# A change to a kernel

A Trainium2 kernel in Tile. Each change is traced through the code before it is run; then its result is given, and at the end why.

## The inputs

From the reference program:

~~~python
D_MODEL = 1024
BATCH = 1
SEQ = 256
DEPTH = 2
MEM_LEN = 256
DA_HEADS = 8
DA_HEAD_DIM = 64
DA_V_DIM = 2 * DA_HEAD_DIM
DA_WIDTH = DA_HEADS * DA_V_DIM
QK_WIDTH = DA_HEADS * 2 * DA_HEAD_DIM
LAMBDA_INIT_SCALE = 0.1
CONV_WIDTH = 512
CONV_K = 3
MEM_HEADS = 4
MEM_HEAD_DIM = 128
MEM_WIDTH = MEM_HEADS * MEM_HEAD_DIM
N_BRANCH = 3
ROPE_THETA = 10000.0
Q_BLOCK = 128
N_EXPERTS = 16
N_GROUPS = 4
EXPERTS_PER_GROUP = N_EXPERTS // N_GROUPS
TOP_K = 2
D_FF_EXPERT = 512
EXPERT_BLOCK = 128
LN_EPS = 1e-5
RMS_EPS = 1e-5
DEEPNORM_ALPHA = (2 * DEPTH) ** 0.25
DEEPNORM_BETA = (8 * DEPTH) ** -0.25
IN_SIZES = (QK_WIDTH, QK_WIDTH, DA_WIDTH, CONV_WIDTH, CONV_WIDTH, CONV_WIDTH, MEM_WIDTH, N_BRANCH * D_MODEL)
IN_COLS = sum(IN_SIZES)
IN_SPLITS = tuple(sum(IN_SIZES[:i + 1]) for i in range(len(IN_SIZES) - 1))
kernel_name = 'hybrid_diffattn_shortconv_memxattn_grouped_moe'
~~~

The reference program's inputs, by name, type and shape:

~~~text
x: float32 [1, 256, 1024]
mem: float32 [1, 256, 1024]
positions: int32 [1, 256]
w_in: float32 [2, 1024, 8192]
lambda_q1: float32 [2, 64]
lambda_k1: float32 [2, 64]
lambda_q2: float32 [2, 64]
lambda_k2: float32 [2, 64]
diff_subln_g: float32 [2, 128]
conv_w: float32 [2, 3, 512]
w_mem_kv: float32 [2, 1024, 1024]
w_br_attn: float32 [2, 1024, 1024]
w_br_conv: float32 [2, 512, 1024]
w_br_mem: float32 [2, 512, 1024]
w_out: float32 [2, 1024, 1024]
ln1_g: float32 [2, 1024]
ln1_b: float32 [2, 1024]
ln2_g: float32 [2, 1024]
ln2_b: float32 [2, 1024]
w_router: float32 [1024, 16]
router_bias: float32 [16]
w_exp_gate: float32 [2, 16, 1024, 512]
w_exp_up: float32 [2, 16, 1024, 512]
w_exp_down: float32 [2, 16, 512, 1024]
~~~

## The kernel

This version passes the check below.

~~~python
import math
from contextlib import ExitStack, nullcontext
import numpy as np
import concourse.bass as bass
import concourse.tile as tile
from concourse import mybir
from concourse.bass import ds
from concourse._compat import with_exitstack
F32 = mybir.dt.float32
F32R = mybir.dt.float32r
BF = mybir.dt.bfloat16
I32 = mybir.dt.int32
AF = mybir.ActivationFunctionType
OP = mybir.AluOpType
AX = mybir.AxisListType
PE = mybir.EngineType.PE
D = 1024
S = 256
DEPTH = 2
H = 8
KD = D // 128
E = 16
EG = 4
CAP = 64
FF = 512
ALPHA = (2 * DEPTH) ** 0.25
EPS = 1e-5
NEG = -1.0e30
LAM = [0.8 - 0.6 * math.exp(-0.3 * l) for l in range(DEPTH)]
TWO_PI = 2.0 * math.pi
C1 = 6.28125
C2 = float(np.float32(math.floor((TWO_PI - C1) * 2 ** 20) / 2 ** 20))
C3 = float(np.float32(TWO_PI - C1 - C2))
MAGIC = 12582912.0
REV = (0, 0, 0, 1)
WARM = 20
WARM2 = 0
FILL = 20700
NU = 5
BETWEEN = 3
AHEAD = 8
MORE = 3
STEADY = 9
HL_BUFS = 6
S_BUFS = 12
X_BUFS = 3
L_BUFS = 15
@with_exitstack
def trunk(ctx: ExitStack, tc: tile.TileContext, x, mem, positions, w_in, lq1, lk1, lq2, lk2, subln, conv_w,
          w_kv, w_ba, w_bc, w_bm, w_out, ln1_g, ln1_b, ln2_g, ln2_b, w_router, r_bias, w_eg, w_eu, w_ed,
          cst, out):
    nc = tc.nc
    const = ctx.enter_context(tc.tile_pool(name="const", bufs=1))
    sb = ctx.enter_context(tc.tile_pool(name="sb", bufs=1))
    ps = ctx.enter_context(tc.tile_pool(name="ps", bufs=1, space=bass.MemoryType.PSUM))
    ctx.enter_context(tc.manual_schedule(engines={PE}))
    def bank(shape, tag="g", dtype=F32):
        return ps.tile(shape, dtype, name="ps_" + tag, tag=tag, bufs=4)
    def big(shape, dtype, name):
        return sb.tile(shape, dtype, name=name, tag="L", bufs=L_BUFS)
    def small(shape, dtype, name):
        return sb.tile(shape, dtype, name=name, tag="S", bufs=S_BUFS)
    def other(shape, dtype, name):
        return sb.tile(shape, dtype, name=name, tag="X", bufs=X_BUFS)
    def row_bcast(src, n):
        return bass.AP(tensor=src.tensor, offset=src.offset, ap=[[0, 128], [1, n]])
    def ws(w, c0):
        return [((slice(0, 8),), w[:, c0:c0 + 256].rearrange("(k p) n -> p k n", p=128))], (8, 256)
    def mv(w, r0, c0):
        return [((slice(0, 4),), w[r0:r0 + 512, c0:c0 + 512].rearrange("(k p) n -> p k n", p=128))], (4, 512)
    def proj_tiles(w, p):
        return [([((slice(0, 4),), w[2 * p + i].rearrange("(p k) n -> p k n", p=128)[:, h * 4:h * 4 + 4, :])], (4, 512))
                for h in range(2) for i in range(2)]
    def down_tiles(w, p):
        return [([((slice(0, 2),), w[2 * p + i].rearrange("(p k) n -> p k n", p=128)[:, h * 2:h * 2 + 2, :])], (2, 1024))
                for h in range(2) for i in range(2)]
    def rows(w, r0):
        return [((slice(0, 2),), w[r0:r0 + 256, :].rearrange("(k p) n -> p k n", p=128))], (2, 1024)
    plan = []
    def plan_mem(l):
        plan.extend([ws(w_kv[l], 0), ws(w_kv[l], 256), mv(w_kv[l], 0, 512), mv(w_kv[l], 512, 512)])
    for l in range(DEPTH):
        wi = w_in[l]
        plan_mem(l)
        for p in range(4):
            plan += [ws(wi, p * 256), ws(wi, 1024 + p * 256)]
            if p % 2 == 0:
                c = 2048 + (p // 2) * 512
                plan += [mv(wi, 0, c), mv(wi, 512, c)]
        plan += [ws(wi, 4608), ws(wi, 4864)]
        for j in range(2):
            plan += [ws(wi, 4096 + j * 256), ws(wi, 3584 + j * 256), ws(wi, 3072 + j * 256)]
        for j in range(4):
            c = j * 256
            plan += [ws(wi, 5120 + i * 1024 + c) for i in range(3)]
            if 0 < j < 3:
                plan.append(rows(w_out[l], c - 256))
            plan.append(ws(w_ba[l], c))
            plan.append(([((slice(0, 4),), w_bc[l][:, c:c + 256].rearrange("(k p) n -> p k n", p=128)),
                          ((slice(4, 8),), w_bm[l][:, c:c + 256].rearrange("(k p) n -> p k n", p=128))],
                         (8, 256)))
        plan += [rows(w_out[l], 512), rows(w_out[l], 768)]
        plan += proj_tiles(w_eg[l], 0) + proj_tiles(w_eu[l], 0)
        for p in range(E // 2):
            if p + 1 < E // 2:
                plan += proj_tiles(w_eg[l], p + 1)
            plan += down_tiles(w_ed[l], p)
            if p + 1 < E // 2:
                plan += proj_tiles(w_eu[l], p + 1)
    raws = {}
    state = {"fetched": 0, "taken": 0, "ahead": AHEAD}
    def fetch():
        i = state["fetched"]
        if i >= len(plan):
            return
        state["fetched"] = i + 1
        parts, (a, b) = plan[i][:2]
        t = sb.tile([128, a, b], F32, name="raw", tag="L", bufs=L_BUFS)
        for (sl,), src in parts:
            nc.sync.dma_start(t[:, sl, :], src)
        raws[i] = t
    def ahead(n=None):
        if n is not None:
            state["ahead"] = n
        while state["fetched"] < min(len(plan), state["taken"] + state["ahead"]):
            fetch()
    def after(ins):
        return tc.issue_after(ins.ins) if ins is not None else nullcontext()
    halves, ready = [], []
    def pump(n=1):
        while n > 0:
            if not halves:
                i = state["taken"]
                if i == len(plan):
                    return
                state["taken"] = i + 1
                raw = raws.pop(i)
                a, b = plan[i][1]
                for h in range(2):
                    if (a, b) == (8, 256):
                        halves.append((raw[:, :, h * 128:(h + 1) * 128], [128, 8, 128]))
                    else:
                        halves.append((raw[:, h * (a // 2):(h + 1) * (a // 2), :], [128, a // 2, b]))
            src, shape = halves.pop(0)
            hi = sb.tile(shape, F32R, name="hi", tag="hi", bufs=HL_BUFS)
            lo = sb.tile(shape, F32R, name="lo", tag="lo", bufs=HL_BUFS)
            with after(state.get("act")):
                nc.scalar.activation(hi, src, AF.Copy)
            with after(state.get("dve")):
                nc.vector.tensor_tensor(lo, src, hi.bitcast(F32), op=OP.subtract)
            ready.append((hi, lo))
            n -= 1
            if not halves:
                ahead()
    def whole():
        assert not halves and not ready
        i = state["taken"]
        state["taken"] = i + 1
        ahead()
        return raws.pop(i)
    def use():
        if not ready:
            pump()
        return ready.pop(0)
    def take():
        return use(), use()
    def split(hi, lo, src, scale=None):
        if scale is None:
            return (nc.scalar.activation(hi, src, AF.Copy),
                    nc.vector.tensor_tensor(lo, src, hi.bitcast(F32), op=OP.subtract))
        nc.scalar.activation(hi, src, AF.Copy, scale=scale)
        nc.vector.scalar_tensor_tensor(lo, src, scale, hi.bitcast(F32), op0=OP.mult, op1=OP.subtract)
    mm = nc.tensor.matmul
    def ws_block(dst, w, act, k0=0, n=8):
        (wh, wl), (ah, al) = w, act
        for k in range(n):
            mm(dst, wh[:, k0 + k, :], ah[:, k, :], start=(k == 0), stop=False)
            mm(dst, wh[:, k0 + k, :], al[:, k, :], start=False, stop=False)
        for k in range(n):
            mm(dst, wl[:, k0 + k, :], ah[:, k, :], start=False, stop=(k == n - 1))
    ones = const.tile([128, 128], F32, name="ones")
    jp = const.tile([128, 128], I32, name="jp")
    nc.gpsimd.iota(jp, pattern=[[1, 128]], base=0, channel_multiplier=-1)
    mts = {}
    def load_mem(l, eng):
        mt = big([128, 2, D], F32, "mt")
        for t in range(2):
            eng.dma_start(mt[:, t, :], mem[0, t * 128:(t + 1) * 128, :])
        mts[l] = mt
    load_mem(0, nc.sync)
    fetch()
    fetch()
    xt = big([128, 2, D], F32, "xt")
    for t in range(2):
        nc.sync.dma_start(xt[:, t, :], x[0, t * 128:(t + 1) * 128, :])
    ahead()
    posi = small([128, S], I32, "posi")
    nc.scalar.dma_start(posi, row_bcast(positions[0], S))
    cc = const.tile([128, 2], F32, name="cc")
    nc.scalar.dma_start(cc, cst)
    prow = small([62, 128], F32, "prow")
    r0 = 0
    for a, n in ((subln, DEPTH), (conv_w.rearrange("l i (b p) -> (l i b) p", p=128), 12 * DEPTH),
                 (ln1_g.rearrange("l (k p) -> (l k) p", p=128), KD * DEPTH),
                 (ln1_b.rearrange("l (k p) -> (l k) p", p=128), KD * DEPTH),
                 (lq1, 1), (lk1, 1), (lq2, 1), (lk2, 1)):
        src = a if n > 1 else bass.AP(tensor=a.tensor, offset=a.offset, ap=[[128, 1], [1, 128]])
        nc.gpsimd.dma_start(prow[r0:r0 + n, :], src)
        r0 += n
    wr_raw = small([128, KD, E], F32, "wr_raw")
    nc.gpsimd.dma_start(wr_raw, w_router.rearrange("(k p) e -> p k e", p=128))
    rb = const.tile([128, E], F32, name="rb")
    nc.gpsimd.dma_start(rb, row_bcast(r_bias, E))
    i64 = const.tile([128, CAP], F32, name="i64")
    nc.gpsimd.iota(i64, pattern=[[1, CAP]], base=1, channel_multiplier=0, allow_small_or_imprecise_dtypes=True)
    dec16 = const.tile([128, E], F32, name="dec16")
    nc.gpsimd.iota(dec16, pattern=[[-1, E]], base=E, channel_multiplier=0, allow_small_or_imprecise_dtypes=True)
    ident = const.tile([128, 128], F32, name="ident")
    nc.vector.tensor_scalar(ident, jp, 0.0, None, op0=OP.is_equal)
    identb = const.tile([128, 128], BF, name="identb")
    nc.vector.tensor_copy(identb, ident)
    before = const.tile([128, 128], BF, name="before")
    nc.vector.tensor_scalar(before, jp, 0.0, None, op0=OP.is_gt)
    cmask = const.tile([128, 128], F32, name="cmask")
    nc.vector.tensor_scalar(cmask, jp, 0.0, NEG, op0=OP.is_gt, op1=OP.mult)
    onesb = const.tile([128, 128], BF, name="onesb")
    nc.vector.memset(onesb, 1.0)
    nc.gpsimd.memset(ones, 1.0)
    mhalf = const.tile([128, 4], F32, name="mhalf")
    nc.gpsimd.memset(mhalf, -0.5)
    cmask2 = cmask[:, None, :].to_broadcast([128, 2, 128])
    def transposed(src):
        th, tl = big([128, KD, S], F32R, "th"), big([128, KD, S], F32R, "tl")
        for k in range(0, KD, 2):
            b = bank([128, 2, S])
            for a in range(2):
                for t in range(2):
                    nc.tensor.transpose(b[:, a, t * 128:(t + 1) * 128],
                                        src[:, t, (k + a) * 128:(k + a + 1) * 128], ident)
            state["last"] = split(th[:, k:k + 2, :], tl[:, k:k + 2, :], b)
        return th, tl
    def gain_shift(g, b):
        gb = big([128, 2, D], F32, "gb")
        nc.gpsimd.dma_start(gb[:, 0, :], row_bcast(g, D))
        nc.gpsimd.dma_start(gb[:, 1, :], row_bcast(b, D))
        return gb
    def rsqrt(v):
        nc.gpsimd.tensor_scalar(v, v, EPS, None, op0=OP.add)
        nc.gpsimd.tensor_tensor(v, v, mhalf[:, 0:1], op=OP.pow)
    def residual(xt, acc, st, t):
        sm = sb.tile([128, 2], F32, name="rsum", bufs=2)
        nm, rstd = st[:, 0, t:t + 1], st[:, 1, t:t + 1]
        for c in range(2):
            v = xt[:, t, c * 512:(c + 1) * 512]
            nc.vector.scalar_tensor_tensor(v, v, ALPHA, acc[c], op0=OP.mult, op1=OP.add, accum_out=sm[:, c:c + 1])
        nc.vector.tensor_scalar(nm, sm[:, 0:1], sm[:, 1:2], -1.0 / D, op0=OP.add, op1=OP.mult)
        sq = small([128, D], BF, "sqx")
        nc.scalar.activation(sq, xt[:, t, :], AF.Square, bias=nm, accum_out=rstd)
        nc.gpsimd.tensor_scalar(rstd, rstd, 1.0 / D, EPS, op0=OP.mult, op1=OP.add)
        nc.gpsimd.tensor_tensor(rstd, rstd, mhalf[:, 0:1], op=OP.pow)
    def normalise(dst, src, st, gb, t, step=D):
        nc.vector.scalar_tensor_tensor(dst[:, t, :], src[:, t, :], st[:, 0, t:t + 1], gb[:, 0, :],
                                       op0=OP.add, op1=OP.mult)
        for c in range(0, D, step):
            v, b = dst[:, t, c:c + step], gb[:, 1, c:c + step]
            nc.vector.scalar_tensor_tensor(v, v, st[:, 1, t:t + 1], b, op0=OP.mult, op1=OP.add)
    kv = {}
    def mem_units(l):
        act = mT.pop(l)
        km = [small([128, 2, S], F32, "km") for _ in range(2)]
        vm = [small([128, 512], F32, "vm") for _ in range(2)]
        kv[l] = km, vm
        for j in range(2):
            b = bank([128, 2, S])
            w = take()
            for i in range(2):
                ws_block(b[:, i, :], w[i], act)
                yield 2600
            nc.scalar.activation(km[j], b, AF.Copy)
        yield from mv_units(act, vm)
    def mv_units(act, dsts):
        ah, al = act
        b = [bank([128, 512]) for _ in range(2)]
        for i in range(2):
            w = take()
            for h in range(2):
                wh, wl = w[h]
                for a, ww in ((ah, wh), (al, wh), (ah, wl)):
                    for kk in range(2):
                        k = 4 * i + 2 * h + kk
                        for t in range(2):
                            mm(b[t], a[:, k, t * 128:(t + 1) * 128], ww[:, kk, :],
                               start=(k == 0 and a is ah and ww is wh),
                               stop=(k == KD - 1 and ww is wl))
                yield 2600
        for t in range(2):
            nc.scalar.activation(dsts[t], b[t], AF.Copy)
    mT = {0: transposed(mts.pop(0))}
    state["act"], state["dve"] = state["last"]
    units = mem_units(0)
    for _ in range(NU):
        next(units)
    state["act"] = state["dve"] = None
    xT = transposed(xt)
    for _ in units:
        pass
    posf = small([128, S], F32, "posf")
    nc.vector.tensor_copy(posf, posi)
    ang = small([128, S], F32, "ang")
    nc.vector.tensor_scalar(ang, posf, cc[:, 0:1], None, op0=OP.mult)
    rope = {}
    for name, quarter in (("sin", 0.0), ("cos", 0.25)):
        n = small([128, S], F32, "n")
        nc.vector.tensor_scalar(n, ang, 1.0 / TWO_PI, quarter, op0=OP.mult, op1=OP.add)
        nc.vector.tensor_scalar(n, n, MAGIC, None, op0=OP.add)
        nc.vector.tensor_scalar(n, n, MAGIC, None, op0=OP.subtract)
        r = small([128, S], F32, "r")
        nc.vector.scalar_tensor_tensor(r, n, -C1, ang, op0=OP.mult, op1=OP.add)
        nc.vector.scalar_tensor_tensor(r, n, -C2, r, op0=OP.mult, op1=OP.add)
        nc.vector.scalar_tensor_tensor(r, n, -C3, r, op0=OP.mult, op1=OP.add)
        if quarter:
            nc.vector.tensor_scalar(r, r, math.pi / 2, None, op0=OP.add)
        nc.vector.tensor_scalar(n, r, math.pi, -TWO_PI, op0=OP.is_gt, op1=OP.mult)
        nc.vector.tensor_add(r, r, n)
        nc.vector.tensor_scalar(n, r, -math.pi, TWO_PI, op0=OP.is_lt, op1=OP.mult)
        nc.vector.tensor_add(r, r, n)
        nc.vector.tensor_scalar(r, r, 3.1415925, -3.1415925, op0=OP.min, op1=OP.max)
        tab = const.tile([128, S], F32, name=name)
        if quarter:
            nc.scalar.activation(tab, r, AF.Sin)
        else:
            nc.scalar.activation(tab, r, AF.Sin, scale=cc[:, 1:2])
        rope[name] = tab
    cosb = rope["cos"][:, None, :].to_broadcast([128, 2, S])
    sinb = rope["sin"][:, None, :].to_broadcast([128, 2, S])
    par, wr = {}, []
    def columns():
        b = bank([128, 62])
        nc.tensor.transpose(b, prow, ident[0:62, 0:62])
        pcol = const.tile([128, 62], F32, name="pcol")
        nc.vector.tensor_copy(pcol, b)
        lpr = const.tile([128, 2], F32, name="lpr")
        nc.vector.tensor_mul(lpr, pcol[:, 58:62:2], pcol[:, 59:62:2])
        par["cw"] = pcol[:, 2:26].rearrange("p (l i b) -> p l i b", l=DEPTH, i=3)
        gcol = pcol[:, 26:58].rearrange("p (a l k) -> p a l k", a=2, l=DEPTH)
        wbs = small([128, 2, DEPTH, E], F32, "wbs")
        for l in range(DEPTH):
            wg, wb = const.tile([128, KD, E], F32, name=f"wr{l}"), small([128, KD, E], F32, "wb")
            nc.vector.tensor_mul(wg, wr_raw, gcol[:, 0, l, :, None].to_broadcast([128, KD, E]))
            nc.vector.tensor_mul(wb, wr_raw, gcol[:, 1, l, :, None].to_broadcast([128, KD, E]))
            for i, w in enumerate((wg, wb)):
                nc.vector.tensor_reduce(wbs[:, i, l, :], w.rearrange("p k e -> p e k"), axis=AX.X, op=OP.add)
            wr.append(wg)
        par["subs"] = const.tile([128, DEPTH], F32, name="subs")
        for l in range(DEPTH):
            nc.vector.tensor_scalar(par["subs"][:, l:l + 1], pcol[:, l:l + 1], 1.0 - LAM[l], None, op0=OP.mult)
        return lpr, wbs
    def sums(lpr, wbs):
        lexp = const.tile([128, 2, DEPTH], F32, name="lexp")
        for l in range(DEPTH):
            b = bank([128, 2])
            mm(b, ones[64 * l:64 * l + 64, :], lpr[64 * l:64 * l + 64, :], start=True, stop=True)
            nc.scalar.activation(lexp[:, :, l], b, AF.Exp)
        nlam = par["nlam"] = const.tile([128, DEPTH], F32, name="nlam")
        nc.vector.tensor_sub(nlam, lexp[:, 1, :], lexp[:, 0, :])
        for l in range(DEPTH):
            nc.vector.tensor_scalar(nlam[:, l:l + 1], nlam[:, l:l + 1], -LAM[l], None, op0=OP.add)
        b = bank([128, 2, DEPTH, E])
        mm(b, ones, wbs, start=True, stop=True)
        wsum = par["wsum"] = const.tile([128, DEPTH, E], F32, name="wsum")
        nc.scalar.activation(wsum, b[:, 0], AF.Copy)
        bw = par["bw"] = const.tile([128, DEPTH, E], F32, name="bw")
        nc.vector.tensor_tensor(bw, b[:, 1], rb[:, None, :].to_broadcast([128, DEPTH, E]), op=OP.add)
    def proj(l, xT, qk, vt, br, late2):
        def one():
            b = bank([128, 2, S])
            w = take()
            for i in range(2):
                ws_block(b[:, i, :], w[i], xT)
                yield 2600
            return b
        for p in range(4):
            for nm in ("q", "k"):
                b = yield from one()
                sw = other([128, 2, S], F32, "sw")
                for o in (0, 64):
                    nc.scalar.activation(sw[o:o + 32], b[o + 32:o + 64], AF.Copy)
                    nc.scalar.activation(sw[o + 32:o + 64], b[o:o + 32], AF.Copy)
                r = small([128, 2, S], F32, nm)
                nc.vector.tensor_mul(r, b, cosb)
                nc.vector.tensor_mul(sw, sw, sinb)
                nc.vector.tensor_add(r, r, sw)
                qk[p, nm] = r
            if p % 2 == 0:
                c = (p // 2) * 512
                yield from mv_units(xT, [vt[:, t, c:c + 512] for t in range(2)])
                qk[p // 2, "v"] = True
        qm = [small([128, 2, S], F32, "qm") for _ in range(2)]
        for j in range(2):
            b = yield from one()
            nc.scalar.activation(qm[j], b, AF.Copy)
        br["qm"] = qm
        for j in range(2):
            b = yield from one()
            cu = small([128, 2, S], F32, "cu")
            nc.scalar.activation(cu, b, AF.Copy)
            b = yield from one()
            z = small([128, 2, S], F32, "z")
            nc.vector.tensor_mul(z, b, cu)
            y = small([128, 2, S], F32, "y")
            for i in range(2):
                c = [par["cw"][:, l, tap, 2 * j + i:2 * j + i + 1] for tap in range(3)]
                nc.vector.tensor_scalar(y[:, i, :], z[:, i, :], c[2], None, op0=OP.mult)
                for sh, w in ((1, c[1]), (2, c[0])):
                    nc.vector.scalar_tensor_tensor(y[:, i, sh:], z[:, i, :S - sh], w, y[:, i, sh:],
                                                   op0=OP.mult, op1=OP.add)
            b = yield from one()
            nc.vector.tensor_mul(y, b, y)
            late2()
            ych, ycl = br["c"]
            split(ych[:, 2 * j:2 * j + 2, :], ycl[:, 2 * j:2 * j + 2, :], y)
    def softmax_parts(b, width, scale, n=2):
        st = sb.tile([128, 3, 2], F32, name="smm", bufs=4)
        nc.vector.tensor_reduce(st[:, 0, :n], b, axis=AX.X, op=OP.max)
        nc.vector.tensor_scalar(st[:, 0, :n], st[:, 0, :n], -scale, None, op0=OP.mult)
        p = small([128, n, width], F32, "p")
        for c in range(n):
            nc.scalar.activation(p[:, c, :], b[:, c, :], AF.Exp, scale=scale, bias=st[:, 0, c:c + 1],
                                 accum_out=st[:, 1, c:c + 1])
        nc.vector.reciprocal(st[:, 2, :n], st[:, 1, :n])
        return p, st[:, 2, :]
    def attention(l, p, qk, vt, yT, fill, values):
        q, k = qk.pop((p, "q")), qk.pop((p, "k"))
        probs = {}
        segs = ((0, 128), (128, 384))
        for h in range(2):
            st = sb.tile([128, 3, 2, 2], F32, name="sm", bufs=4)
            bs = [bank([128, 384], "acc") for _ in range(2)]
            for qb in range(2):
                for c in range(2):
                    r = slice(64 * c, 64 * c + 64)
                    mm(bs[c][:, segs[qb][0]:segs[qb][1]], q[r, h, qb * 128:(qb + 1) * 128],
                       k[r, h, 0:128 * (qb + 1)], start=True, stop=True)
            pr = []
            for c in range(2):
                d = bs[c].rearrange("p (a b) -> p a b", b=128)[:, 0:3:2, :]
                nc.vector.tensor_add(d, d, cmask2)
                for qb in range(2):
                    nc.vector.tensor_reduce(st[:, 0, c, qb:qb + 1], bs[c][:, segs[qb][0]:segs[qb][1]],
                                            axis=AX.X, op=OP.max)
            nc.vector.tensor_scalar(st[:, 0], st[:, 0], -0.125, None, op0=OP.mult)
            for c in range(2):
                e = small([128, 384], F32, "p")
                for qb in range(2):
                    sl = slice(*segs[qb])
                    nc.scalar.activation(e[:, sl], bs[c][:, sl], AF.Exp, scale=0.125,
                                         bias=st[:, 0, c, qb:qb + 1], accum_out=st[:, 1, c, qb:qb + 1])
                pr.append(e)
            nc.vector.reciprocal(st[:, 2], st[:, 1])
            nc.vector.tensor_scalar(st[:, 2, 1], st[:, 2, 1], par["nlam"][:, l:l + 1], None, op0=OP.mult)
            for qb in range(2):
                sl = slice(*segs[qb])
                nc.vector.tensor_scalar(pr[1][:, sl], pr[1][:, sl], st[:, 2, 1, qb:qb + 1], None, op0=OP.mult)
                nc.vector.scalar_tensor_tensor(pr[0][:, sl], pr[0][:, sl], st[:, 2, 0, qb:qb + 1], pr[1][:, sl],
                                               op0=OP.mult, op1=OP.add)
            probs[h] = pr[0]
        fill(6000)
        aT = []
        for h in range(2):
            b = bank([128, 3, 128], "acc")
            for i in range(3):
                nc.tensor.transpose(b[:, i, :], probs[h][:, i * 128:(i + 1) * 128], ident)
            a = small([128, 3, 128], F32, "aT")
            nc.scalar.activation(a, b, AF.Copy)
            aT.append(a)
        fill(2600)
        values(p // 2)
        o = bank([128, 2, 2, 128], "acc")
        for h in range(2):
            c = (2 * p + h) * 128
            a = aT[h]
            mm(o[:, h, 0, :], a[:, 0, :], vt[:, 0, c:c + 128], start=True, stop=True)
            mm(o[:, h, 1, :], a[:, 1, :], vt[:, 0, c:c + 128], start=True, stop=False)
            mm(o[:, h, 1, :], a[:, 2, :], vt[:, 1, c:c + 128], start=False, stop=True)
        sq = small([128, 128], F32, "sq")
        ss = sb.tile([128, 2, 2], F32, name="ss", bufs=2)
        for h in range(2):
            for qb in range(2):
                nc.scalar.activation(sq, o[:, h, qb, :], AF.Square, scale=128.0 ** -0.5,
                                     accum_out=ss[:, h, qb:qb + 1])
        ss4 = ss.rearrange("p a b -> p (a b)")
        nc.gpsimd.tensor_scalar(ss4, ss4, EPS, None, op0=OP.add)
        nc.gpsimd.tensor_tensor(ss4, ss4, mhalf, op=OP.pow)
        on = small([128, 2, 2, 128], F32, "on")
        nc.vector.tensor_mul(on, o, ss[:, :, :, None].to_broadcast([128, 2, 2, 128]))
        fill(2600)
        b = bank([128, 2, S], "acc")
        for h in range(2):
            for qb in range(2):
                nc.tensor.transpose(b[:, h, qb * 128:(qb + 1) * 128], on[:, h, qb, :], ident)
        split(yT[0][:, 2 * p:2 * p + 2, :], yT[1][:, 2 * p:2 * p + 2, :], b, par["subs"][:, l:l + 1])
    def mem_attention(l, br, fill, late2):
        km, vm = kv.pop(l)
        qm = br["qm"]
        for h0 in (0, 2):
            probs = []
            for h in (h0, h0 + 1):
                b = bank([128, 2, S], "acc")
                for qb in range(2):
                    mm(b[:, qb, :], qm[h // 2][:, h % 2, qb * 128:(qb + 1) * 128], km[h // 2][:, h % 2, :], start=True, stop=True)
                pr, rc = softmax_parts(b, S, 128.0 ** -0.5)
                for qb in range(2):
                    nc.vector.tensor_scalar(pr[:, qb, :], pr[:, qb, :], rc[:, qb:qb + 1], None, op0=OP.mult)
                probs.append(pr)
            fill(5200)
            pT = []
            for i in range(2):
                b = bank([128, 2, S], "acc")
                for qb in range(2):
                    for m in range(2):
                        nc.tensor.transpose(b[:, m, qb * 128:(qb + 1) * 128],
                                            probs[i][:, qb, m * 128:(m + 1) * 128], ident)
                a = small([128, 2, S], F32, "pT")
                nc.scalar.activation(a, b, AF.Copy)
                pT.append(a)
            fill(2600)
            b = bank([128, 2, S], "acc")
            for i in range(2):
                h = h0 + i
                for m in range(2):
                    mm(b[:, i, :], vm[m][:, h * 128:(h + 1) * 128], pT[i][:, m, :], start=(m == 0), stop=(m == 1))
            late2()
            ymh, yml = br["m"]
            split(ymh[:, h0:h0 + 2, :], yml[:, h0:h0 + 2, :], b)
    def mixers(l, xT, done):
        qk, br = {}, {}
        vt = big([128, 2, D], F32, "vt")
        yT = []
        def late():
            yT.extend([big([128, KD, S], F32R, "yh"), big([128, KD, S], F32R, "yl")])
        def late2():
            if "c" in br:
                return
            ch, cl = big([128, KD, S], F32R, "ch"), big([128, KD, S], F32R, "cl")
            br["c"] = ch[:, 0:4, :], cl[:, 0:4, :]
            br["m"] = ch[:, 4:8, :], cl[:, 4:8, :]
        gen = proj(l, xT, qk, vt, br, late2)
        def fill(ns):
            while ns > 0:
                try:
                    ns -= next(gen)
                except StopIteration:
                    return
        def values(i):
            while (i, "v") not in qk:
                next(gen)
        for p in range(4):
            if not par:
                fill(5000)
                args = columns()
                fill(5000)
                sums(*args)
            while (p, "k") not in qk:
                next(gen)
            fill(2600)
            if p == 0:
                late()
            attention(l, p, qk, vt, yT, fill, values)
        while "qm" not in br:
            next(gen)
        mem_attention(l, br, fill, late2)
        for _ in gen:
            pass
        acc = None
        def out_proj(j):
            nonlocal acc
            if acc is None:
                acc = [[bank([128, 512], "acc") for _ in range(2)] for _ in range(2)]
            js = j if isinstance(j, tuple) else (j,)
            steps = []
            for j in js:
                w = take()
                m = ms[j]
                steps += [(j, i, a, ww) for i in range(2)
                          for a, ww in ((m[0], w[i][0]), (m[1], w[i][0]), (m[0], w[i][1]))]
            n = len(steps)
            for g in (range(2),) if len(js) == 1 else ((0,), (1,)):
                for s, (j, i, a, ww) in enumerate(steps):
                    for t in g:
                        for c in range(2):
                            mm(acc[t][c], a[:, i, t * 128:(t + 1) * 128], ww[:, 0, c * 512:(c + 1) * 512],
                               start=(j == 0 and s == 0), stop=(j == 3 and s == n - 1))
                    if len(js) > 1 and s == (n - 1, BETWEEN)[g[0]]:
                        done(g[0] and 2, acc)
                if len(js) > 1 and g[0]:
                    done(1, acc)
        ms = []
        for j in range(4):
            tg = []
            for i in range(3):
                b = bank([128, 2, S])
                w = take()
                for h in range(2):
                    ws_block(b[:, h, :], w[h], xT)
                t = small([128, 2, S], F32, "tg")
                nc.scalar.activation(t, b, AF.Tanh, scale=0.5)
                tg.append(t)
            if 0 < j < 3:
                out_proj(j - 1)
            prods = [bank([128, 2, S])]
            w = take()
            for h in range(2):
                ws_block(prods[0][:, h, :], w[h], yT)
            w = take()
            for i, k0 in ((0, 0), (1, 4)):
                b = bank([128, 2, S])
                for h in range(2):
                    ws_block(b[:, h, :], w[h], br["c" if i == 0 else "m"], k0, 4)
                prods.append(b)
            for i in range(3):
                nc.vector.scalar_tensor_tensor(tg[i], tg[i], 1.0, prods[i], op0=OP.add, op1=OP.mult)
                if i:
                    nc.vector.tensor_add(tg[0], tg[0], tg[i])
            mh = small([128, 2, S], F32R, "mh")
            ml = small([128, 2, S], F32R, "ml")
            split(mh, ml, tg[0], 0.5)
            ms.append((mh, ml))
        ahead(AHEAD + MORE)
        out_proj((2, 3))
        return acc
    def turn(xt, t, copies):
        rT = []
        for k in range(0, KD, 4):
            b = bank([128, 4, 128])
            for i in range(4):
                nc.tensor.transpose(b[:, i, :], xt[:, t, (k + i) * 128:(k + i + 1) * 128], ident)
            r = other([128, 4, 128], F32, "rT")
            if copies[k // 4]:
                nc.vector.tensor_copy(r, b)
            else:
                nc.scalar.activation(r, b, AF.Copy)
            rT.append(r)
        return rT
    def scores(l, rT, lt, t):
        b = bank([E, 128])
        for k in range(KD):
            mm(b, wr[l][:, k, :], rT[k // 4][:, k % 4, :], start=(k == 0), stop=(k == KD - 1))
        return nc.scalar.activation(lt[:, t * 128:(t + 1) * 128], b, AF.Copy)
    def route(l, lt, st):
        def rt(shape, name, dtype=F32):
            return sb.tile(shape, dtype, name=name)
        nm, rstd = st[:, 0, :], st[:, 1, :]
        b2 = bank([128, 2, E])
        for t in range(2):
            nc.tensor.transpose(b2[:, t, :], lt[:, t * 128:(t + 1) * 128], ident[0:E, 0:E])
        warm(WARM)
        sh = [128, 2, E]
        v = nc.vector
        lg, l2, key, asb, gw = rt(sh, "lg"), rt(sh, "l2"), rt(sh, "key"), rt(sh, "asb", BF), rt(sh, "gw")
        og = rt([128, 2, 4], "og")
        mx = rt([128, 6, 2], "mx")
        col = lambda i, t: mx[:, i, t:t + 1]
        T = range(2)
        for t in T:
            v.scalar_tensor_tensor(lg[:, t], par["wsum"][:, l, :], nm[:, t:t + 1], b2[:, t, :], op0=OP.mult, op1=OP.add)
        for t in T:
            v.scalar_tensor_tensor(lg[:, t], lg[:, t], rstd[:, t:t + 1], par["bw"][:, l, :], op0=OP.mult, op1=OP.add)
        oh = [rt(sh, f"oh{i}") for i in range(2)]
        def first_of_max(src, i, dst):
            v.tensor_reduce(mx[:, i, :], src, axis=AX.X, op=OP.max)
            for t in T:
                v.scalar_tensor_tensor(key[:, t], src[:, t], col(i, t), dec16, op0=OP.is_equal, op1=OP.mult)
            v.tensor_reduce(mx[:, 2 + i, :], key, axis=AX.X, op=OP.max)
            for t in T:
                v.tensor_scalar(dst[:, t], key[:, t], col(2 + i, t), None, op0=OP.is_equal)
        first_of_max(lg, 0, oh[0])
        v.tensor_reduce(og.rearrange("p t g -> p (t g)"), oh[0].rearrange("p t (g e) -> p (t g) e", g=4),
                        axis=AX.X, op=OP.max)
        v.scalar_tensor_tensor(l2, oh[0], NEG, lg, op0=OP.mult, op1=OP.add)
        v.tensor_scalar(og, og, 1.0, -NEG, op0=OP.subtract, op1=OP.mult)
        v.tensor_tensor(l2.rearrange("p t (g e) -> p (t g) e", g=4), l2.rearrange("p t (g e) -> p (t g) e", g=4),
                        og.rearrange("p t g -> p (t g)")[:, :, None].to_broadcast([128, 8, 4]), op=OP.add)
        first_of_max(l2, 1, oh[1])
        v.tensor_add(asb, oh[0], oh[1])
        b = bank([128, 3, E])
        mm(b[:, 0, :], before, asb[:, 0, :], start=True, stop=True)
        mm(b[:, 1, :], onesb, asb[:, 0, :], start=True, stop=False)
        mm(b[:, 1, :], before, asb[:, 1, :], start=False, stop=True)
        mm(b[:, 2, :], onesb, asb[:, 0, :], start=True, stop=False)
        mm(b[:, 2, :], onesb, asb[:, 1, :], start=False, stop=True)
        slot = rt(sh, "slot")
        v.scalar_tensor_tensor(slot, b[:, 0:2, :], 1.0, asb, op0=OP.add, op1=OP.mult)
        warm(WARM2)
        yield slot
        cnti = rt([128, 1], "cnti", I32)
        v.tensor_reduce(cnti, b[:, 2, :], axis=AX.X, op=OP.max)
        g = nc.gpsimd
        w2, w1 = mx[:, 4, :], mx[:, 5, :]
        g.tensor_tensor(w2, mx[:, 1, :], mx[:, 0, :], op=OP.subtract)
        nc.scalar.activation(w2, w2, AF.Exp)
        g.tensor_scalar(w1, w2, 1.0, None, op0=OP.add)
        v.reciprocal(w1, w1)
        g.tensor_tensor(w2, w2, w1, op=OP.mult)
        gx, rem = rt(sh, "gx"), rt(sh, "rem")
        g.tensor_tensor(gw, oh[0], w1[:, :, None].to_broadcast(sh), op=OP.mult)
        g.tensor_tensor(rem, oh[1], w2[:, :, None].to_broadcast(sh), op=OP.mult)
        g.tensor_tensor(gw, gw, rem, op=OP.add)
        gp = rt([128, 2, E, 3], "gp", BF)
        g.tensor_copy(gp[:, :, :, 0], gw)
        g.tensor_tensor(rem, gw, gp[:, :, :, 0], op=OP.subtract)
        g.tensor_copy(gp[:, :, :, 1], rem)
        g.tensor_tensor(rem, rem, gp[:, :, :, 1], op=OP.subtract)
        g.tensor_copy(gp[:, :, :, 2], rem)
        g.tensor_scalar(gx, slot, CAP + 0.5, 1.0 / ALPHA, op0=OP.is_ge, op1=OP.mult)
        g.tensor_tensor(gx, gx, gw, op=OP.mult)
        yield gx, gp, cnti
    def overflow(l, xt, gx):
        xf = big([128, KD, S], F32, "xf")
        for k in range(0, KD, 2):
            b = bank([128, 2, S])
            for a in range(2):
                for t in range(2):
                    nc.tensor.transpose(b[:, a, t * 128:(t + 1) * 128],
                                        xt[:, t, (k + a) * 128:(k + a + 1) * 128], ident)
            nc.vector.tensor_copy(xf[:, k:k + 2, :], b)
        with tc.For_i(0, E, 1) as e:
            pr = []
            for w in (w_eg[l], w_eu[l]):
                b = [bank([128, FF]) for _ in range(2)]
                for k in range(KD):
                    wt = other([128, FF], F32, "wt")
                    nc.sync.dma_start(wt, w[ds(e, 1), k * 128:(k + 1) * 128, :].rearrange("o p n -> p (o n)"))
                    for t in range(2):
                        mm(b[t], xf[:, k, t * 128:(t + 1) * 128], wt, start=(k == 0), stop=(k == KD - 1))
                pr.append(b)
            hs = []
            for t in range(2):
                hx = other([128, FF], F32, "hx")
                nc.scalar.activation(hx, pr[0][t], AF.Silu)
                nc.vector.tensor_mul(hx, pr[1][t], hx)
                hs.append(hx)
            hT = big([128, 4, S], F32, "hTx")
            for t in range(2):
                b = bank([128, 4, 128])
                for f in range(4):
                    nc.tensor.transpose(b[:, f, :], hs[t][:, f * 128:(f + 1) * 128], ident)
                nc.vector.tensor_copy(hT[:, :, t * 128:(t + 1) * 128], b)
            for c in range(2):
                b = [bank([128, 512]) for _ in range(2)]
                for f in range(4):
                    wt = other([128, 512], F32, "wt")
                    nc.sync.dma_start(wt, w_ed[l][ds(e, 1), f * 128:(f + 1) * 128, c * 512:(c + 1) * 512]
                                      .rearrange("o p n -> p (o n)"))
                    for t in range(2):
                        mm(b[t], hT[:, f, t * 128:(t + 1) * 128], wt, start=(f == 0), stop=(f == 3))
                for t in range(2):
                    v = xt[:, t, c * 512:(c + 1) * 512]
                    nc.vector.scalar_tensor_tensor(v, b[t], gx[:, t, ds(e, 1)], v, op0=OP.mult, op1=OP.add)
    def warm(n):
        if n:
            b = bank([128, 4, 128])
            for _ in range(n):
                for i in range(4):
                    mm(b[:, i, :], identb, onesb, start=True, stop=True)
    def moe(l, xt, lt, st, gb):
        routing = route(l, lt, st)
        slot = next(routing)
        xh, xl = big([128, 2, D], F32R, "xh"), big([128, 2, D], F32R, "xl")
        def turned(a, t):
            return a[:, t, :].rearrange("q (k p) -> q p k", k=KD)
        for t in range(2):
            normalise(xt, xt, st, gb, t)
            nc.scalar.activation(turned(xh, t), xt[:, t, :], AF.Copy)
            nc.vector.tensor_tensor(turned(xl, t), xt[:, t, :], turned(xh, t).bitcast(F32), op=OP.subtract)
        PF, XG, CT, GS = {}, {}, {}, {}
        def places(g):
            pf = small([128, 2, EG, CAP], F32R, "pf")
            ins = nc.vector.tensor_tensor(pf, i64[:, None, None, :].to_broadcast([128, 2, EG, CAP]),
                                          slot[:, :, g * EG:(g + 1) * EG, None].to_broadcast([128, 2, EG, CAP]),
                                          op=OP.is_equal)
            if g == 0:
                state["dve"] = ins
            PF[g] = pf
        def gather(g):
            xg = XG[g] = big([128, KD, EG * CAP], F32, "xg")
            pf = PF[g]
            for k in range(0, KD, 2):
                b = bank([128, 2, EG * CAP])
                for a in range(2):
                    yield
                    for i, xs in enumerate((xh, xl)):
                        for t in range(2):
                            mm(b[:, a], xs[:, t, (k + a) * 128:(k + a + 1) * 128], pf[:, t],
                               start=(i == 0 and t == 0), stop=(i == 1 and t == 1))
                if k % 4:
                    nc.vector.tensor_copy(xg[:, k:k + 2], b)
                else:
                    nc.scalar.activation(xg[:, k:k + 2], b, AF.Copy)
        def scatter_maps(g):
            pd = small([128, 2, 2, 2 * CAP], BF, "pd")
            nc.scalar.activation(pd, PF[g].bitcast(F32).rearrange("p t (i e) s -> p t i (e s)", i=2), AF.Copy)
            yield
            b = bank([128, 2, 2, 4])
            for i in range(2):
                for t in range(2):
                    e = g * EG + 2 * i
                    mm(b[:, i, :, 0:3], pd[:, t, i], gp[:, t, e:e + 2, :], start=(t == 0), stop=(t == 1))
            gs = sb.tile([128, 2], F32, name="gs", bufs=2)
            for j in range(2):
                r = slice(j * CAP, (j + 1) * CAP)
                nc.vector.tensor_reduce(gs[r], b[r, :, j, 0:3], axis=AX.X, op=OP.add)
            GS[g] = gs
            yield
            b = bank([128, 2, S])
            for i in range(2):
                for t in range(2):
                    mm(b[:, i, t * 128:(t + 1) * 128], pd[:, t, i], identb, start=True, stop=True)
            CT[g] = small([128, 2, S], F32R, "ct")
            nc.scalar.activation(CT[g], b, AF.Copy)
        def group(g):
            places(g)
            yield from gather(g)
            yield from scatter_maps(g)
            yield
        state["ahead"] = STEADY
        prep = group(0)
        next(prep)
        gx, gp, cnti = next(routing)
        next(routing, None)
        for _ in range(KD):
            next(prep)
        acc = [[bank([128, 512], "acc") for _ in range(2)] for _ in range(2)]
        state["act"] = state["dve"] = None
        both = (slice(0, CAP), slice(CAP, 2 * CAP))
        def project(p, mid=None):
            b = bank([128, FF])
            xg, c = XG[p // 2], (p % 2) * 2 * CAP
            for h in range(2):
                w = whole(), whole()
                for kk in range(4):
                    k = 4 * h + kk
                    for i in range(2):
                        mm(b[both[i]], xg[:, k, c + i * CAP:c + (i + 1) * CAP], w[i][:, kk, :],
                           start=(k == 0), stop=(k == KD - 1))
                if h == 0 and mid:
                    mid()
            return b
        def silu(b):
            r = small([128, FF], F32, "gate")
            nc.scalar.activation(r, b, AF.Silu)
            return r
        def gated(p, u, g):
            h = small([128, 4, 128], F32, "h")
            nc.vector.scalar_tensor_tensor(h.rearrange("q f p -> q p f"), u.rearrange("q (p f) -> q p f", f=4),
                                           GS[p // 2][:, p % 2:p % 2 + 1], g.rearrange("q (p f) -> q p f", f=4),
                                           op0=OP.mult, op1=OP.mult)
            return h
        def hidden(h):
            b = bank([128, 4, 128])
            for f in range(4):
                nc.tensor.transpose(b[:, f, :], h[:, f, :], ident)
            hT = small([128, 4, 128], F32, "hT")
            nc.scalar.activation(hT[:, 0:2], b[:, 0:2], AF.Copy)
            nc.vector.tensor_copy(hT[:, 2:4], b[:, 2:4])
            return hT
        def down(h):
            bs = [bank([128, 512]) for _ in range(2)]
            for j in range(2):
                w = whole(), whole()
                for c in range(2):
                    for f in range(2):
                        for i in range(2):
                            mm(bs[c][both[i]], h[:, 2 * j + f, both[i]], w[i][:, f, c * 512:(c + 1) * 512],
                               start=(j == 0 and f == 0), stop=(j == 1 and f == 1))
            ys = []
            for b in bs:
                yh, yl = small([128, 512], F32R, "yh"), small([128, 512], F32R, "yl")
                split(yh, yl, b)
                ys.append((yh, yl))
            return ys
        def combine(p, ys, cs=(0, 1)):
            ct = CT[p // 2]
            for t in range(2):
                for c in cs:
                    for i in range(2):
                        mm(acc[t][c], ct[:, p % 2, t * 128:(t + 1) * 128], ys[c][i],
                           start=(p == 0 and i == 0), stop=(p == E // 2 - 1 and i == 1))
        def steps(n):
            for _ in range(n):
                next(prep, None)
        last = E // 2 - 1
        g = silu(project(0))
        for _ in prep:
            pass
        u = project(0)
        pend = None
        for p in range(last + 1):
            h = gated(p, u, g)
            if p % 2 == 0 and p // 2 + 1 < E // EG:
                prep = group(p // 2 + 1)
            if p == last - 1:
                xt = big([128, 2, D], F32, "xt")
                for t in range(2):
                    nc.vector.tensor_tensor(xt[:, t, :], turned(xl, t).bitcast(F32), turned(xh, t).bitcast(F32),
                                            op=OP.add)
                if l + 1 < DEPTH:
                    load_mem(l + 1, nc.gpsimd)
            hT = []
            if p < last:
                steps(4)
                g = silu(project(p + 1, lambda: hT.append(hidden(h))))
            else:
                if l + 1 < DEPTH:
                    mT[l + 1] = transposed(mts.pop(l + 1))
                hT.append(hidden(h))
            if pend is not None:
                combine(*pend)
            steps(4)
            pend = p, down(hT[0])
            steps(4)
            if p < last:
                u = project(p + 1)
            else:
                most = nc.values_load(cnti[0:1, 0:1], min_val=0, max_val=S)
                with tc.If(most > CAP):
                    overflow(l, xt, gx)
        for c in range(2):
            combine(*pend, (c,))
        return xt, acc
    for l in range(DEPTH):
        gb, rT, st = [], [], sb.tile([128, 2, 2], F32, name="lnst", bufs=2)
        lt = small([E, S], F32, "lt")
        def done(t, acc):
            if t == 0:
                gb.append(gain_shift(ln1_g[l], ln1_b[l]))
            if t == 2:
                rT.append(turn(xt, 0, REV[0:2]))
                return
            residual(xt, acc[t], st, t)
            if t == 1:
                scores(l, rT[0], lt, 0)
                rT.append(turn(xt, 1, REV[2:4]))
                state["act"] = scores(l, rT[1], lt, 1)
        mixers(l, xT, done)
        xt, acc = moe(l, xt, lt, st, gb[0])
        last = l + 1 == DEPTH
        gb, st = gain_shift(ln2_g[l], ln2_b[l]), sb.tile([128, 2, 2], F32, name="lnst", bufs=2)
        for t in range(2):
            residual(xt, acc[t], st, t)
        src, xt = xt, big([128, 2, D], F32, "xt")
        for t in range(2):
            normalise(xt, src, st, gb, t, 512 if last else D)
            if last:
                for c in range(2):
                    sl = slice(c * 512, (c + 1) * 512)
                    (nc.sync, nc.scalar)[c].dma_start(out[0, t * 128:(t + 1) * 128, sl], xt[:, t, sl])
        if not last:
            units = mem_units(l + 1)
            ns = 0
            while ns < FILL:
                ns += next(units)
            xT = transposed(xt)
            for _ in units:
                pass
_INS = ['x', 'mem', 'positions', 'w_in', 'lambda_q1', 'lambda_k1', 'lambda_q2', 'lambda_k2', 'diff_subln_g',
        'conv_w', 'w_mem_kv', 'w_br_attn', 'w_br_conv', 'w_br_mem', 'w_out', 'ln1_g', 'ln1_b', 'ln2_g', 'ln2_b',
        'w_router', 'router_bias', 'w_exp_gate', 'w_exp_up', 'w_exp_down']
def _consts():
    inv = (10000.0 ** (-np.arange(0, 64, 2, dtype=np.float64) / 64)).astype(np.float32)
    sign = np.where((np.arange(128) // 32) % 2 == 0, -1.0, 1.0).astype(np.float32)
    return np.stack([np.tile(inv, 4), sign], axis=1)
def kernel(**inputs):
    import concourse.bacc as bacc
    from concourse.bass_utils import run_bass_kernel_spmd
    nc = bacc.Bacc("TRN2", target_bir_lowering=False, num_devices=1)
    arrays, args = {}, []
    for name in _INS:
        a = np.ascontiguousarray(inputs[name])
        arrays["in_" + name] = a
        args.append(nc.dram_tensor("in_" + name, a.shape, mybir.dt.from_np(a.dtype), kind="ExternalInput").ap())
    arrays["consts"] = _consts()
    args.append(nc.dram_tensor("consts", arrays["consts"].shape, F32, kind="ExternalInput").ap())
    args.append(nc.dram_tensor("out_0", (1, S, D), F32, kind="ExternalOutput").ap())
    with tile.TileContext(nc) as tc:
        trunk(tc, *args)
    r = run_bass_kernel_spmd(nc, [arrays], core_ids=[0])
    return r.results[0]["out_0"]
~~~

## The check

Each version is built for the chip and then run in the instruction-level simulator with its race detector on. The run must end, and the outputs must be finite and agree with the reference within bounds. A version can fail by a data race, a semaphore race, a deadlock, NaN or inf, wrong values, a read of memory that it has not written, or a refusal by the build. The simulator fills memory that was never written with NaN and refuses most reads of bytes that still belong to an earlier tile. Tile gives a tile its slot at its first write; tiles of one tag take their slots in the order in which the code first writes them, while other ready work may be reordered; a deadlock over slots is found when the kernel is built.

## Change 1, to the kernel above

~~~diff
--- before.py
+++ after.py
@@ -38,13 +38,13 @@
 FILL = 20700
 NU = 5
 BETWEEN = 3
-AHEAD = 8
-MORE = 3
-STEADY = 9
-HL_BUFS = 6
+AHEAD = 7
+LATE = 15
+EARLY = 8
+STEADY = 15
 S_BUFS = 12
 X_BUFS = 3
-L_BUFS = 15
+L_BUFS = 19
 @with_exitstack
 def trunk(ctx: ExitStack, tc: tile.TileContext, x, mem, positions, w_in, lq1, lk1, lq2, lk2, subln, conv_w,
           w_kv, w_ba, w_bc, w_bm, w_out, ln1_g, ln1_b, ln2_g, ln2_b, w_router, r_bias, w_eg, w_eu, w_ed,
@@ -142,8 +142,8 @@
                     else:
                         halves.append((raw[:, h * (a // 2):(h + 1) * (a // 2), :], [128, a // 2, b]))
             src, shape = halves.pop(0)
-            hi = sb.tile(shape, F32R, name="hi", tag="hi", bufs=HL_BUFS)
-            lo = sb.tile(shape, F32R, name="lo", tag="lo", bufs=HL_BUFS)
+            both = sb.tile([128, 2] + shape[1:], F32R, name="hl", tag="L", bufs=L_BUFS)
+            hi, lo = both[:, 0], both[:, 1]
             with after(state.get("act")):
                 nc.scalar.activation(hi, src, AF.Copy)
             with after(state.get("dve")):
@@ -625,7 +625,7 @@
             ml = small([128, 2, S], F32R, "ml")
             split(mh, ml, tg[0], 0.5)
             ms.append((mh, ml))
-        ahead(AHEAD + MORE)
+        ahead(LATE)
         out_proj((2, 3))
         return acc
     def turn(xt, t, copies):
@@ -782,7 +782,7 @@
                 state["dve"] = ins
             PF[g] = pf
         def gather(g):
-            xg = XG[g] = big([128, KD, EG * CAP], F32, "xg")
+            xg = XG[g] = sb.tile([128, KD, EG * CAP], F32, name="xg", tag="G", bufs=2)
             pf = PF[g]
             for k in range(0, KD, 2):
                 b = bank([128, 2, EG * CAP])
@@ -899,6 +899,7 @@
             if p % 2 == 0 and p // 2 + 1 < E // EG:
                 prep = group(p // 2 + 1)
             if p == last - 1:
+                state["ahead"] = EARLY
                 xt = big([128, 2, D], F32, "xt")
                 for t in range(2):
                     nc.vector.tensor_tensor(xt[:, t, :], turned(xl, t).bitcast(F32), turned(xh, t).bitcast(F32),
~~~

### Trace

1. The diff, hunk by hunk.
 - Constants: `AHEAD` 8→7, `MORE` removed, `LATE = 15`, `EARLY = 8`, `STEADY` 9→15, `HL_BUFS` removed, `L_BUFS` 15→19.
 - `pump`: the separate `hi` and `lo` tiles become one tile `both` of `[128, 2] + shape[1:]` in tag "L", with `hi` and `lo` as views.
 - `mixers`: `ahead(AHEAD + MORE)` (11) becomes `ahead(LATE)` (15).
 - `gather`: `xg` moves from tag "L" to tag "G", 2 buffers.
 - `moe`: `state["ahead"] = EARLY` is set at `p == last - 1`.

2. Space. An L slot is 8 KiB (`[128, 8, 256]` F32). Old large tags: L 15×8 = 120, hi 6×4 = 24, lo 24, giving 168 KiB. New: L 19×8 = 152, G 2×8 = 16, giving 168 KiB. The combined tile is 2×1024×4 = 8192 bytes for both `[128,8,128]` and the halves `[128,2,512]` and `[128,1,1024]`, so no slot grows. The total does not change.

3. Names and views. `both` in `pump` is local, and `both` in `moe` is a different local tuple. `MORE` and `HL_BUFS` have no remaining reader. `both[:, 0]` has the old shape. ScalarE writes `hi`, then VectorE reads it and writes `lo`. Tile tracks these accesses, and the views are disjoint. Every byte of either view is written before a matmul reads it.

4. G tag. `XG[g]` is read by `project` for pairs 2g and 2g+1. `group(g+1)` first writes its xg during pair 2g, after XG[g-1] had its last `project` in the preceding pair. At most two are live, which closes this.

5. The L tag now orders raw, combined and `big` tiles together. Does 19 cover every program point? At the start there are mt, xt, th, tl, 7 raws and 2 combined tiles, which is small. In `proj` the peak is xt, th, tl, vt, two yT tiles, ch and cl = 8. Raws are 7, and a take holds 2 combined tiles, giving 17. In layer 1 the depth is 8, giving 18. The gate loop adds nothing: each take's matmuls come before the next take in code. This part fits.

6. The end of `mixers`. Let T be the plan index of `rows(w_out[l], 512)`, so T+1 is `rows(w_out[l], 768)`. The takes come in pairs, so `halves` and `ready` are empty. `ahead(LATE)` fetches until `fetched = T + 15`. Raws T..T+14 are live, 15 of them; the plan continues with the expert weights, so it does not run out. th, tl, vt, yT, ch and cl have had their last read. xt is still needed by `residual(xt, acc[t], st, t)`. That makes 16.

7. `out_proj((2, 3))`, first trip `j = 2`.
 - `take()` pumps half 0 of raw T: combined tile c1, live 1 + 15 + 1 = 17.
 - Half 1: c2, live 18.
 - `if not halves: ahead()` then fetches raw T+15. Raw T has had its last read, so raws T+1..T+15 are 15 and the total is 1 + 15 + 2 = 18.

8. Second trip `j = 3`.
 - `state["taken"] = i + 1` makes taken T+2, and nothing is fetched yet.
 - Half 0 of raw T+1 writes c3: xt 1, raws T+1..T+15 15, c1..c3 3, total 19. The last slot is gone.
 - Half 1 reads the same raw T+1 and writes c4. This needs a twentieth slot.

9. Can one of the 19 be freed without c4, since excess by program position alone is not a proof?
 - c1 and c2: `for g in (range(2),) if len(js) == 1 else ((0,), (1,))` runs all 12 steps for t = 0 and then all 12 for t = 1. The j=2 weights are read again in the t = 1 pass. That pass follows the t = 0 pass, whose last three steps read `w[1]` of j = 3, which is c4. PE is under `manual_schedule(engines={PE})`, so the traced order holds.
 - c3 is likewise read in both passes, and its t = 1 reads come after the c4 matmuls of t = 0.
 - Raw T+1: its second half is the source of c4's own activation and subtract, so it cannot be released before c4 is written.
 - Raws T+2..T+15: their readers are `whole()` uses in `project` and `down`, later on PE than these passes.
 - xt: `residual` for t = 0 needs `acc[0]`, which finishes with the step that reads c4. Later reads by `turn` and `normalise` follow that.
 
 None of the 19 can go. The question stays open only over order: could raw T+15 take its slot after c4? Its `dma_start` is traced in the `ahead()` at the end of the j = 2 take, before c3 and c4. First writes within one tag keep code order, so raw T+15 holds a slot first.

10. Why the former version held: the old depth of 11 gave xt + 11 raws = 12 of 15 L slots, and the four hi/lo pairs had six slots of their own. The new code puts the four pairs in the same pool as a deeper prefetch.

11. Remaining places. On entry to `moe`: gb, xt and 15 raws = 17, then xh and xl = 19, just fitting. `project` holds two `whole()` raws plus 15 prefetched, plus xh and xl = 19, also fitting. At `p == last - 1`: xh, xl, 15 raws, new xt and mt = 19, and EARLY then stops fetching until the depth falls to 8. In the `p == last` trip: xt, mt, th, tl and about 8 to 10 raws, below 19. These close, with nothing spare.

12. Weighing. Names, space, view coverage and the G pool hold. The demand at `out_proj((2, 3))` is 1 + 15 + 4 = 20 slots against 19, met already in layer 0. Each holder waits on matmuls that need c4, while c4 waits for a slot. This does not depend on timing, so the expected result is a slot deadlock found when the kernel is built, before any value or race can matter.

Verdict before the run: it deadlocks (chance of passing: 8 in 100).

### Result

The version deadlocked.

~~~text
DeadlockException: Deadlock detected!
Tile hl_3349 (needed by I-3350, InstActivation from kernel.py::148) is waiting for a slot of tag 'L' of pool 'sb' (bufs=19); all of that tag's slots are held by hl_3338, hl_3341, hl_3346, raw_2960, raw_3028, raw_3087, raw_3146, raw_3205, raw_3261, raw_3322, raw_3324, raw_3326, raw_3328, raw_3330, raw_3332, raw_3334, raw_3336, raw_3344, xt_76.
If the tiles on a line above must be live at the same time, raise bufs= for their tag or give some of them another tag.
  line 985, in kernel: with tile.TileContext(nc) as tc:
~~~

## Trying a fix

Steps 8 and 9 found this fault: hl_3349 is the twentieth tile, c4, and its 19 holders are xt_76, fifteen raws and three hl tiles. `LATE = 15` set it off. A repair that keeps the two passes must leave four combined tiles room beside `xt`, so the prefetch may hold 14.

~~~diff
--- before.py
+++ after.py
@@ -40,5 +40,5 @@
 BETWEEN = 3
 AHEAD = 7
-LATE = 15
+LATE = 14
 EARLY = 8
 STEADY = 15
~~~

With `LATE = 14` the joint output projection needs 1 + 14 + 4 = 19 slots, so c4 gets one. `gb` then waits for c1 or c2; the t = 1 pass frees them without reading `gb`. Space does not change. In `moe`, `STEADY` again fills 19 with two current raws, 15 ahead, `xh` and `xl`; old `xt` and `gb` are released independently of those raws. The lack of any spare slot is the remaining risk. Chance of passing: 85 in 100.

The patched version passed the check.

The run confirms that a prefetch of 14 clears the slot cycle and that `STEADY = 15` builds with it; the patched version was not run on a chip. It does not test the `xg`, combined-tile or `EARLY` hunks alone. The patch cures the fault and gives up one raw tile of prefetch at the end of `mixers`. The two-pass loop in `out_proj` is another place where a mend could be tried, since it keeps all four combined tiles live; no such mend was run.

## Why change 1 failed

A tile that must live until a later tile of its own tag is used cannot lend that tile its slot. The rule follows from the slot message and the order of first writes in one tag. Before the change, the prefetch could not starve `hi` and `lo`, because each had a tag of its own with six slots, and "L" held 12 of its 15.

On a chip. The build stops while the instructions are being ordered, so no program exists and nothing reaches a chip.

The trace in hindsight. Steps 7 to 9 decided the case, and they hold. Step 12 says too broadly that each holder waits on matmuls that need c4: raw T+1, which is raw_2960, waits only for the activation and the subtract that fill c4, as step 9 says. The place of raw_3344 among the holders, numbered between hl_3341 and hl_3346, agrees with the order in step 9: that fetch had its slot first. The name xt_76 fits step 12's "met already in layer 0". Step 11's totals lay beyond the point where the first build stopped. In the patched version the entry to `moe` holds 14 raws, one fewer than that step counted, while `STEADY = 15` still brings the count in `project` to 19, and that version passed.

To carry over. When short-lived working tiles are moved into a tag shared with a prefetch queue, count prefetched tiles, long-lived tiles and the largest set of working tiles that one consumer holds at once. Do it wherever that sum can be largest, and include the source tile still being split. A sum above the number of slots is a deadlock only if no holder can be released before the waiting tile has its slot.
